# A change to a kernel

A Trainium2 kernel in Tile. Each change is traced through the code before it is run; then its result is given, and at the end why.

## The inputs

From the reference program:

~~~python
D_MODEL = 1024
BATCH = 1
SEQ = 1024
DEPTH = 2
CHUNK = 64
N_MIXERS = 2
N_S5 = (DEPTH + 1) // 2
N_GLA = DEPTH // 2
S5_GROUP = 16
S5_GROUPS = D_MODEL // S5_GROUP
S5_STATE = 64
DT_MIN = 1e-3
DT_MAX = 1e-1
GLA_HEADS = 4
GLA_QK = D_MODEL // 2
GLA_DK = GLA_QK // GLA_HEADS
GLA_DV = D_MODEL // GLA_HEADS
GLA_GATE_RANK = 16
GLA_GATE_TAU = 16.0
GLA_IN = 2 * GLA_QK + D_MODEL + GLA_GATE_RANK + D_MODEL
D_FF = 4 * D_MODEL
EPS = 1e-6
kernel_name = "chunk_causal_s5_gla_hybrid"
~~~

The reference program's inputs, by name, type and shape:

~~~text
x: float32 [1, 1024, 1024]
c: float32 [1, 1024]
w_ada: float32 [2, 1024, 6144]
b_ada: float32 [2, 6144]
norm_mix: float32 [2, 1024]
norm_mlp: float32 [2, 1024]
s5_a_re: float32 [1, 64, 64]
s5_a_im: float32 [1, 64, 64]
s5_log_dt: float32 [1, 64]
s5_b_re: float32 [1, 64, 64, 16]
s5_b_im: float32 [1, 64, 64, 16]
s5_c_re: float32 [1, 64, 16, 64]
s5_c_im: float32 [1, 64, 16, 64]
s5_d: float32 [1, 1024]
s5_w_glu: float32 [1, 1024, 2048]
gla_w_in: float32 [1, 1024, 3088]
gla_w_gate2: float32 [1, 16, 512]
gla_b_gate: float32 [1, 512]
gla_g_norm: float32 [1, 1024]
gla_w_out: float32 [1, 1024, 1024]
w_ff1: float32 [2, 1024, 4096]
w_ff2: float32 [2, 4096, 1024]
norm_final: float32 [1024]
~~~

## The kernel

This version passes the check below. Parts that the changes do not touch are left out, as marked.

~~~python
import math
from contextlib import ExitStack
import concourse.bass as bass
import concourse.tile as tile
from concourse import mybir
from concourse.masks import make_identity
from concourse._compat import with_exitstack
F32 = mybir.dt.float32
F32R = mybir.dt.float32r
I32 = mybir.dt.int32
AF = mybir.ActivationFunctionType
ALU = mybir.AluOpType
PSUM = bass.MemoryType.PSUM
DRAM = bass.MemoryType.DRAM
P = 128
L = 1024
D = 1024
KT = D // P
NT = L // P
FF = 4096
TAU = 8
WCOL = 1056
MAGIC = 12582912.0
EPS = 1e-6
PI = math.pi
TWO_PI = 6.283185
def _split12(v):
    m, e = math.frexp(v)
    return math.ldexp(round(math.ldexp(m, 12)), e - 12)
INV2PI = 1.0 / (2.0 * PI)
INV_A = _split12(INV2PI)
INV_B = _split12(INV2PI - INV_A)
INV_C = INV2PI - INV_A - INV_B
@with_exitstack
def trunk_kernel(ctx, tc, x, c, w_ada, b_ada, norm_mix, norm_mlp, s5_a_re, s5_a_im, s5_log_dt, s5_b_re, s5_b_im,
                 s5_c_re, s5_c_im, s5_d, s5_w_glu, gla_w_in, gla_w_gate2, gla_b_gate, gla_g_norm, gla_w_out,
                 w_ff1, w_ff2, norm_final, out, stop=None):
    nc = tc.nc
    V, S, G, T = nc.vector, nc.scalar, nc.gpsimd, nc.tensor
    cp = ctx.enter_context(tc.tile_pool(name="cp", bufs=1))
    dp = ctx.enter_context(tc.tile_pool(name="dp", bufs=1, space=DRAM))
    ps = ctx.enter_context(tc.tile_pool(name="ps", bufs=1, space=PSUM))
    wp = ctx.enter_context(tc.tile_pool(name="wp", bufs=1))
    def tt(out, a, b, op, e=None):
        (e or V).tensor_tensor(out=out, in0=a, in1=b, op=op)
    def stt(out, a, s, b, op0, op1):
        V.scalar_tensor_tensor(out=out, in0=a, scalar=s, in1=b, op0=op0, op1=op1)
    def ts(out, a, s1, op0, s2=None, op1=None, e=None):
        kw = {} if op1 is None else {"op1": op1}
        (e or V).tensor_scalar(out=out, in0=a, scalar1=s1, scalar2=s2, op0=op0, **kw)
    def act(out, a, f, **kw):
        S.activation(out=out, in_=a, func=f, **kw)
    def f32(ap):
        return ap.bitcast(F32)
    def bank(tag="mm"):
        return ps.tile([P, 512], F32, tag=tag, name=tag, bufs={"mm": 6, "tp": 2}[tag])
    def stg():
        return pools["st"].tile([P, WCOL], F32, tag="stg", name="stg", bufs=3)
    def stage(src, view=None):
        t = stg()[:, :1024]
        nc.sync.dma_start(out=t if view is None else view(t), in_=src)
        return t
    WSEQ = ["wa"] * 4 + ["mp"] * 5 + ["wa"] * 11 + (["wb"] + ["wa"] * 4) * 5 + ["wa"] * 3
    def wpair():
        pool = WSEQ.pop(0)
        nb = {"wa": 4, "mp": 5, "wb": 1}[pool]
        return [pools[pool].tile([P, WCOL], F32R, tag=t, name=t, bufs=nb) for t in ("wh", "wl")]
    def wsplit(src, view=None, n=1024):
        if src is None:
            s = stg()
            for v, p in view:
                nc.sync.dma_start(out=v(s[:, :n]), in_=p)
            view = None
        else:
            s = stage(src, view)
        h, l = wpair()
        split(h[:, :n], l[:, :n], s[:, :n])
        return (h, l) if view is None else (view(h[:, :n]), view(l[:, :n]))
    def split(h, l, s):
        act(h, s, AF.Copy)
        tt(l, s, f32(h), ALU.subtract)
    def wk():
        return wp.tile([P, 1024], F32, tag="wk", name="wk", bufs=3)
    def row(src, tag="row", bufs=3, pool="ww"):
        t = pools[pool].tile([P, 1024], F32, tag=tag, name="row", bufs=bufs)
        nc.sync.dma_start(out=t, in_=src.to_broadcast([P, 1024]))
        return t
    pools = {}
    def openp(name, side):
        pools[name] = tc.alloc_tile_pool(name=name, bufs=1, side=side, reuse_waits="tile")
        return pools[name]
    def close(*names):
        for n in names:
            pools[n].release()
    zp = openp("zp", "right")
    spb = openp("spb", "right")
    openp("st", "left")
    sp = openp("sp", "left")
    ident = cp.tile([P, P], F32, name="ident")
    make_identity(nc, ident)
    def const(v, name):
        t = cp.tile([P, 1], F32, name=name)
        G.memset(t, v)
        return t
    k_half = cp.tile([P, 8], F32, name="k_half")
    G.memset(k_half, -0.5)
    k_pi2 = const(PI / 2, "k_pi2")
    def rstd_of(ss, n, r=None):
        r = r if r is not None else wp.tile(list(ss.shape), F32, tag="rs", name="rs", bufs=4)
        ts(r, ss, 1.0 / n, ALU.mult, EPS, ALU.add)
        tt(r, r, k_half[:, :ss.shape[1]], ALU.pow, G)
        return r
    def rms(xt, junk):
        ss = wp.tile([P, 1], F32, tag="ss", name="ss", bufs=4)
        act(junk, xt, AF.Square, accum_out=ss)
        return rstd_of(ss, D)
    modr = [[dp.tile([1, D], F32, name=f"mod{i}_{j}") for j in range(6)] for i in range(2)]
    crow = sp.tile([KT, P], F32, name="crow")
# ... lines 119 to 121 left out
    csil = cp.tile([P, KT], F32, name="csil")
    act(csil, ct_ps[:, :KT], AF.Silu)
    csb = sp.tile([P, KT, 32], F32, name="csb")
    V.tensor_copy(out=csb, in_=csil.unsqueeze(2).to_broadcast([P, KT, 32]))
    ones = cp.tile([P, 32], F32, name="ones")
    G.memset(ones, 1.0)
    def ada_sum(l, j):
        acc = pools["ww"].tile([P, 1024], F32, tag="nrow", name="adacc", bufs=1)
        for kt in range(KT):
            w = stage(w_ada[l, kt * P:(kt + 1) * P, 1024 * j:1024 * (j + 1)])
            if kt == 0:
                ts(acc, w, csil[:, 0:1], ALU.mult)
            else:
                stt(acc, w, csil[:, kt:kt + 1], acc, ALU.mult, ALU.add)
        return acc
    def ada_row(l, j, acc):
        bt = wk()[:32, :]
        nc.sync.dma_start(out=bt, in_=b_ada[l:l + 1, 1024 * j:1024 * (j + 1)].to_broadcast([32, 1024]))
        for q in range(2):
            pst = bank()
            T.matmul(pst[:32, :], ones, acc[:, 512 * q:512 * (q + 1)], start=True, stop=True)
            tt(bt[:, 512 * q:512 * q + 512], pst[:32, :], bt[:, 512 * q:512 * q + 512], ALU.add)
        nc.sync.dma_start(out=modr[l][j], in_=bt[0:1, :])
    def gscale(i, j, norm):
        g = row(modr[i][j])
        n = row(norm, tag="nrow", bufs=1)
        stt(g, g, 1.0, n, ALU.add, ALU.mult)
        return g
    def norm_T(h, xt, g, sh, evac, order=(0, 1)):
        r = rms(xt, h)
        stt(h, xt, r, g, ALU.mult, ALU.mult)
        tt(h, h, sh, ALU.add, G)
        for q in order:
            pt = bank("tp")
            for k in range(4):
                T.transpose(pt[:, P * k:P * k + P], h[:, P * (4 * q + k):P * (4 * q + k + 1)], ident)
            evac(q, pt.rearrange("p (k t) -> p k t", k=4))
    def mm3(pst, ah, al, bh, bl, first, last, **kw):
        T.matmul(pst, ah, bh, start=first, stop=False, **kw)
        T.matmul(pst, ah, bl, start=False, stop=False, **kw)
        T.matmul(pst, al, bh, start=False, stop=last, **kw)
    x0 = x[0].rearrange("(c t) d -> c t d", t=TAU)
    def big():
        return wp.tile([P, NT, D], F32, tag="big", name="big", bufs=1)
    xb = big()
    NG2 = 32
    NB = 3
    NU = 3
    prow = sp.tile([96, P], F32, name="prow")
    nc.sync.dma_start(out=prow[0:32, :], in_=s5_a_re[0].rearrange("(q r) p -> q (r p)", r=2))
    nc.sync.dma_start(out=prow[32:64, :], in_=s5_a_im[0].rearrange("(q r) p -> q (r p)", r=2))
    ldt = sp.tile([96, 2], F32, name="ldt")
# ... lines 174 to 176 left out
    drow = sp.tile([8, P], F32, name="drow")
    nc.sync.dma_start(out=drow, in_=s5_d[0:1, :].rearrange("o (b d) -> (o b) d", d=P))
    Eb = [spb.tile([P, 2, 4, 2, P], F32, name=f"Eb{i}") for i in range(NB)]
# ... lines 180 to 187 left out
    arow = sp.tile([24, P], F32, name="arow")
# ... lines 189 to 191 left out
    for kt in range(KT):
        for t in ((0, 1) if kt == 0 else (kt + 1,) if kt + 1 < TAU else ()):
            nc.sync.dma_start(out=xb[:, 7 - t, :], in_=x0[:, t, :])
        for hf in range(2):
# ... lines 196 to 198 left out
            elif n < 12:
                w = zp.tile([P, 1024], F32, tag="pz", name="wada", bufs=9)
            elif n == 15:
                w = spb.tile([P, 2, 4, P], F32, tag="LBT", name="LBT", bufs=NB).rearrange("p i q k -> p (i q k)")
            else:
                w = spb.tile([P, 8, P], F32, tag="U", name="U", bufs=NU).rearrange("p g k -> p (g k)")
# ... lines 205 to 208 left out
    par = sp.tile([P, 3, NG2], F32, name="par")
    act(par, pt[:, :96].rearrange("p (a q) -> p a q", a=3), AF.Copy)
    ar, ai, ld = par[:, 0, :], par[:, 1, :], par[:, 2, :]
    BT = sp.tile([P, NG2, 2, 16], F32, name="BT")
    CT = sp.tile([P, NG2, 2, 16], F32, name="CT")
# ... lines 214 to 222 left out
    dexp = sp.tile([8, 2, 4, 32], F32, name="dexp")
    G.memset(dexp, 0.0)
    dcol = sp.tile([P, 2, 8], F32, name="dcol")
# ... lines 226 to 230 left out
    mask = sp.tile([P, 16], F32, name="mask")
    V.tensor_reduce(out=mask, in_=ident.rearrange("k (q x) -> k x q", q=4)[:, 0:16, :], op=ALU.add,
                    axis=mybir.AxisListType.X)
    kd = dp.tile([8, 32, 8, 240], F32, name="kd")
    Ksb = [sp.tile([P, 2, 240], F32, name=f"Ks{i}") for i in range(2)]
# ... lines 236 to 243 left out
    def small(shape, dt=F32):
        n_s[0] += 1
        return sp.tile(shape, dt, name=f"s{n_s[0]}")
    def rnd(a):
        k = small(list(a.shape))
        ts(k, a, MAGIC, ALU.add)
        ts(k, k, MAGIC, ALU.subtract)
        return k
# ... lines 252 to 282 left out
    m8 = spb.tile(sh1, F32, name="m8")
# ... lines 284 to 344 left out
    def tmp(tag="tmp"):
        return (spb if tag == "tmp" else sp).tile([P, 512], F32, tag=tag, name=tag, bufs=6 if tag == "tmp" else 3)
    def cmul(orr, oi, a_r, a_i, b_r, b_i, view, e=None, tag="tmp"):
        for o, p, q, op in ((orr, b_r, b_i, ALU.subtract), (oi, b_i, b_r, ALU.add)):
            t0, t1 = view(tmp(tag)), view(tmp(tag))
            tt(t0, a_r, p, ALU.mult, e)
            tt(t1, a_i, q, ALU.mult, e)
            tt(o, t0, t1, op, e)
# ... lines 353 to 358 left out
    Ln = small([P, 8, NG2])
    ts(Ln, Lr[:, 0:8, :], -1.0, ALU.mult)
    BB = sp.tile([P, NG2, 3, 16], F32, name="BB")
    fsh = [P, NG2, 16]
    def inputs():
        cmul(BB[:, :, 0, :], BB[:, :, 1, :],
             fr[:, 0, :].unsqueeze(2).to_broadcast(fsh), fr[:, 1, :].unsqueeze(2).to_broadcast(fsh),
             BT[:, :, 0, :], BT[:, :, 1, :], lambda t: t.rearrange("p (q h) -> p q h", h=16))
        act(BB[:, :, 2, :], BB[:, :, 0, :], AF.Copy)
    pt = bank("tp")
    T.transpose(pt[:, :24], arow, ident[:24, :24])
    acol = small([P, 24])
    act(acol, pt[:, :24], AF.Copy)
    mask8 = small([P, 8])
    V.tensor_reduce(out=mask8, in_=ident.rearrange("k (g h) -> k g h", g=8), op=ALU.add, axis=mybir.AxisListType.X)
    sel = small([P, 8, 16])
    V.tensor_reduce(out=sel[:, 0, :], in_=ident.rearrange("k (g h) -> k h g", g=8), op=ALU.add,
                    axis=mybir.AxisListType.X)
    V.tensor_copy(out=sel[:, 1:8, :], in_=sel[:, 0:1, :].to_broadcast([P, 7, 16]))
    cF = small([P, 16])
    cC = small([P, 8])
    for i in range(16):
        G.memset(cF[:, i:i + 1], 8.0 * i)
    for i in range(8):
        G.memset(cC[:, i:i + 1], 128.0 * i)
    def phases(cc, n):
        sh = [P, NG2, n]
        a = small(sh)
        ccb = cc.unsqueeze(1).to_broadcast(sh)
        tt(a, thi.unsqueeze(2).to_broadcast(sh), ccb, ALU.mult)
        k = tmp()[:, :NG2 * n].rearrange("p (q n) -> p q n", n=n)
        ts(k, a, MAGIC, ALU.add)
        ts(k, k, MAGIC, ALU.subtract)
        tt(a, a, k, ALU.subtract)
        tt(k, tlo.unsqueeze(2).to_broadcast(sh), ccb, ALU.mult)
        tt(a, a, k, ALU.add)
        return a
    ph_ = {}
    rot = {}
    def rotation(b):
        sh = [P, 4, 8, 16]
        rt = zp.tile([P, 2, 512], F32, tag="pz", name="rot", bufs=9)
        a = tmp()
        a4 = a.rearrange("p (q c f) -> p q c f", q=4, c=8)
        tt(a4, ph_[8][:, 4 * b:4 * b + 4, :].unsqueeze(3).to_broadcast(sh),
           ph_[16][:, 4 * b:4 * b + 4, :].unsqueeze(2).to_broadcast(sh), ALU.add)
        k = tmp()
        ts(k, a, MAGIC, ALU.add)
        ts(k, k, MAGIC, ALU.subtract)
        tt(a, a, k, ALU.subtract)
        yield
        act(rt[:, 1, :], a, AF.Sin, scale=TWO_PI)
        act(rt[:, 0, :], a, AF.Abs)
        act(rt[:, 0, :], rt[:, 0, :], AF.Sin, scale=-TWO_PI, bias=k_pi2)
        rot[b] = rt
    zt, UU, LT, TB, XX = {}, {}, {}, {}, {}
    def feed(b, tag="tp"):
        un = wk().rearrange("p (g k) -> p g k", g=8)
        tt(un.rearrange("c g (t h) -> c t g h", h=16),
           xb[:, :, P * b:P * b + P].rearrange("c t (g h) -> c t g h", h=16),
           rs.unsqueeze(2).unsqueeze(3).to_broadcast([P, 8, 8, 16]), ALU.mult, G)
        pts = []
        for g8 in range(8):
            if g8 % 4 == 0:
                pts.append(bank(tag))
            T.transpose(pts[-1][:, P * (g8 % 4):P * (g8 % 4) + P], un[:, g8, :], ident)
        yield
        U = spb.tile([P, 8, P], F32, tag="U", name="U", bufs=NU)
        for g8 in range(8):
            act(U[:, g8, :], pts[g8 // 4][:, P * (g8 % 4):P * (g8 % 4) + P], AF.Identity,
                scale=gs[:, 1, g8, b:b + 1], bias=gs[:, 0, g8, b:b + 1])
        UU[b] = U
    def run(steps):
        for _ in steps:
            pass
    v4 = lambda t: t.rearrange("p (q k h) -> p q k h", q=4, k=8)
    def tab_e(b):
        qs = slice(4 * b, 4 * b + 4)
        sh = [P, 4, 8, 16]
        E = stg()[:, :1024].rearrange("p (i q k) -> p i q k", i=2, q=4)
        Lq = [t[:, 0:8, qs].rearrange("p k q -> p q k").unsqueeze(3).to_broadcast(sh) for t in (Lr, Li, Ln)]
        Cq = [CT[:, qs, i, :].unsqueeze(2).to_broadcast(sh) for i in range(2)]
        t = [tmp() for _ in range(4)]
        for tx, a_, b_ in ((t[0], Cq[0], Lq[0]), (t[1], Cq[1], Lq[1]), (t[2], Cq[1], Lq[2]), (t[3], Cq[0], Lq[1])):
            tt(v4(tx), a_, b_, ALU.mult)
        Ef = E.rearrange("p i q k -> p i (q k)")
        yield
        tt(Ef[:, 0, :], t[0], t[1], ALU.subtract, G)
        tt(Ef[:, 1, :], t[2], t[3], ALU.subtract, G)
        yield
        eb = Eb[b % NB]
        for r in range(2):
            rr = slice(64 * r, 64 * r + 64)
            act(eb[rr, :, :, r, :], E[rr], AF.Copy)
    def tab_lb(b):
        qs = slice(4 * b, 4 * b + 4)
        sh = [P, 4, 8, 16]
        Rq = [t[:, 1:9, qs].rearrange("p k q -> p q k").unsqueeze(3).to_broadcast(sh) for t in (Lr, Li)]
        Bq = [BB[:, qs, i, :].unsqueeze(2).to_broadcast(sh) for i in range(2)]
        LB = stg()[:, :1024].rearrange("p (i q k) -> p i q k", i=2, q=4)
        LBf = LB.rearrange("p i q (k h) -> p i q k h", k=8)
        cmul(LBf[:, 0], LBf[:, 1], Bq[0], Bq[1], Rq[0], Rq[1], v4, G, 'tmpg')
        LBT = spb.tile([P, 2, 4, P], F32, tag="LBT", name="LBT", bufs=NB)
        for i in range(2):
            pt = bank("tp")
            for q in range(4):
                T.transpose(pt[:, P * q:P * q + P], LB[:, i, q, :], ident)
            act(LBT[:, i].rearrange("p q k -> p (q k)"), pt, AF.Copy)
        LT[b] = LBT
    def tab_k(b):
        q0 = 4 * b
        eb = Eb[b % NB]
        Kp = bank("tp")
        for q in range(4):
            for i in range(2):
                T.matmul(Kp[32 * q:32 * q + 32, 0:256], BB[:, q0 + q, i:i + 2, :].rearrange("p i h -> p (i h)"),
                         eb[:, i, q].rearrange("p r k -> p (r k)"), start=(i == 0), stop=(i == 1))
        Kv = Kp[:, 0:256].rearrange("p (r k) -> p r k", r=2)
        Ks = Ksb[b % 2][:, :, 112:240]
        act(Ks[:, :, 16:], Kv[:, :, 16:], AF.Copy)
        for r in range(2):
            stt(Ks[:, r, 0:16], mask, dcol[:, r, b:b + 1], Kv[:, r, 0:16], ALU.mult, ALU.add)
        for r in range(2):
            nc.sync.dma_start(out=kd[b].rearrange("x (q r) k -> r q x k", r=2)[r], in_=Ksb[b % 2][:, r, :])
        Tb = spb.tile([P, 8, P], F32, tag="Tb", name="Tb", bufs=NB)
        k0 = kd[b, 0:16, :, 0:P]
        nc.sync.dma_start(out=Tb, in_=bass.AP(k0.tensor, k0.offset, [[16, TAU]] + [list(v) for v in k0.ap]))
        TB[b] = Tb
    def states(b):
        U, LBT = UU[b], LT[b]
        qs = slice(4 * b, 4 * b + 4)
        Sp = [bank(), bank()]
        for q in range(4):
            for i in range(2):
                for r in range(2):
                    T.matmul(Sp[i][64 * r:64 * r + 64, P * q:P * q + P], LBT[:, i, q, 64 * r:64 * r + 64],
                             U[:, 2 * q + r, :], start=True, stop=True)
        cs_, sn_ = rot[b][:, 0, :], rot[b][:, 1, :]
        W = spb.tile([P, 2, 512], F32, tag="W", name="W", bufs=1)
        t = [tmp() for _ in range(4)]
        tt(t[0], Sp[0], cs_, ALU.mult)
        tt(t[1], Sp[1], sn_, ALU.mult)
        tt(t[2], Sp[1], cs_, ALU.mult)
        tt(t[3], Sp[0], sn_, ALU.mult)
        tt(W[:, 0, :], t[0], t[1], ALU.add)
        tt(W[:, 1, :], t[2], t[3], ALU.subtract)
        R8 = spb.tile([P, 4, P], F32, tag="R8", name="R8", bufs=1)
        act(R8, m8[:, qs].unsqueeze(2).to_broadcast([P, 4, P]), AF.Copy)
        G.memset(R8[:, :, 0:1], 0.0)
        for i in range(2):
            V.tensor_tensor_scan(out=W[:, i, :], data0=R8.rearrange("p q c -> p (q c)"), data1=W[:, i, :],
                                 initial=0.0, op0=ALU.mult, op1=ALU.add)
        X = spb.tile([P, 2, 4, P], F32, tag="X", name="X", bufs=2)
        G.memset(X[:, :, :, 0:1], 0.0)
        vc = lambda a: a.rearrange("p (q c) -> p q c", q=4)[:, :, 0:127]
        t = [tmp() for _ in range(4)]
        tt(t[0], W[:, 0, :], cs_, ALU.mult)
        tt(t[1], W[:, 1, :], sn_, ALU.mult)
        tt(t[2], W[:, 1, :], cs_, ALU.mult)
        tt(t[3], W[:, 0, :], sn_, ALU.mult)
        tt(X[:, 0, :, 1:], vc(t[0]), vc(t[1]), ALU.subtract)
        XX[b] = X
        return V.tensor_tensor(out=X[:, 1, :, 1:], in0=vc(t[2]), in1=vc(t[3]), op=ALU.add)
    def output(b):
        U, Tb, X, eb = UU[b], TB[b], XX[b], Eb[b % NB]
        Yp = [bank(), bank()]
        for q in range(4):
            y = Yp[q // 2][:, 256 * (q % 2):256 * (q % 2) + 256]
            for r in range(2):
                T.matmul(y[:, P * r:P * r + P], U[:, 2 * q + r, :], Tb[:, 2 * q + r, :],
                         start=(q % 2 == 0 and r == 0), stop=False)
        for q in range(4):
            y = Yp[q // 2][:, 256 * (q % 2):256 * (q % 2) + 256]
            for i in range(2):
                T.matmul(y, X[:, i, q, :], eb[:, i, q].rearrange("p r k -> p (r k)"), start=False,
                         stop=(q % 2 == 1 and i == 1))
        z = zp.tile([P, 8, P], F32, tag="pz", name="z", bufs=9)
        zv = z.rearrange("c t (m g h) -> c m g t h", m=2, h=16)
        for m in range(2):
            ins = S.activation(out=zv[:, m], in_=Yp[m].rearrange("c (g t h) -> c g t h", g=4, t=8),
                               func=AF.Gelu_apprx_tanh)
        zt[b] = z
        return ins
    ss = small([P, 8])
    def squares(ts_):
        for t in ts_:
            act(wk(), xb[:, t, :], AF.Square, accum_out=ss[:, t:t + 1])
    with tc.manual_schedule(engines={mybir.EngineType.DVE, mybir.EngineType.Activation, mybir.EngineType.Pool}):
        inputs()
        squares((7, 6))
        e0 = tab_e(0)
        next(e0)
        ph_[16] = phases(cF, 16)
        ph_[8] = phases(cC, 8)
        e1 = tab_e(1)
        next(e1)
        tab_lb(0)
        squares((5,))
        next(e0)
        next(e0, None)
        squares((4, 3))
        run(rotation(0))
        tab_lb(1)
        squares((2,))
        rs = small([P, 8])
        run(rotation(1))
        next(e1)
        r2 = rotation(2)
        next(r2)
        squares((1, 0))
        rstd_of(ss, D, rs)
        f0 = feed(0, "mm")
        next(f0)
        mrow = tmp()
        act(mrow, abk, AF.Copy)
        pt = bank("tp")
        for k in range(4):
            T.transpose(pt[:, P * k:P * k + P], mrow[:, P * k:P * k + P], ident)
        mc = small([P, 2, 8])
        tt(mc.rearrange("p j (i k) -> p (j i) k", k=4), pt.rearrange("p (k i x) -> p i k x", k=4, x=32)[:, :, :, 0],
           acol[:, 0:16].rearrange("p (i k) -> p i k", k=4), ALU.add)
        stt(mc[:, 1, :], mc[:, 1, :], 1.0, acol[:, 16:24], ALU.add, ALU.mult)
        mx = small([P, 2, 8, 8])
        tt(mx, mc.unsqueeze(2).to_broadcast([P, 2, 8, 8]),
           mask8.unsqueeze(1).unsqueeze(3).to_broadcast([P, 2, 8, 8]), ALU.mult)
        pt = bank("tp")
        T.matmul(pt[:, 0:128], sel.rearrange("p t h -> p (t h)"), mx.rearrange("p i g b -> p (i g b)"), start=True,
                 stop=True)
        gs = small([P, 2, 8, 8])
        act(gs.rearrange("p i g b -> p (i g b)"), pt[:, 0:128], AF.Copy)
        next(f0, None)
        next(e1, None)
        next(r2, None)
    tab_k(0)
    run(feed(1))
    tab_k(1)
    for b in range(3, 8):
        run(rotation(b))
    def glu_weights(j, k2s=range(4)):
        wg = []
        for k2 in k2s:
            src = s5_w_glu[0, 2 * k2 * P:(2 * k2 + 2) * P, :].rearrange("(k p) (v n) -> p k v n", p=P, v=2)
            h, l = wsplit(None, [(lambda a, k=k: a.rearrange("p (k v n) -> p k v n", k=2, v=2)[:, k],
                                  src[:, k, :, 256 * j:256 * j + 256]) for k in range(2)])
            wg += [(h[:, 512 * k:512 * k + 512], l[:, 512 * k:512 * k + 512]) for k in range(2)]
        return wg
    for b in range(8):
        last = states(b)
        if b > 0:
            output(b - 1)
        if b + 2 < 8:
            run(feed(b + 2))
            run(tab_e(b + 2))
            tab_lb(b + 2)
            tab_k(b + 2)
        if b == 5:
            sp.release()
            openp("wa", "left")
    with tc.issue_after(last.ins):
        wg = glu_weights(0, range(3))
    last = output(7)
    with tc.issue_after(last.ins):
        wg += glu_weights(0, (3,))
    if stop == "z":
        for b in range(8):
            nc.sync.dma_start(out=out[0].rearrange("(c t) d -> c t d", t=8)[:, :, P * b:P * b + P], in_=zt[b])
        spb.release()
        zp.release()
        for n in ("wa", "st"):
            pools[n].release()
        return
    spb.release()
    openp("ww", "left")
    openp("hp", "left")
    def hT():
        return [[pools["hp"].tile([P, 4, KT, P], F32R, tag="hT", name="hT", bufs=4) for _ in range(2)] for _ in range(2)]
    zT = hT()
    def ztrans(t):
        for q in range(2):
            pt = bank("tp")
            for k in range(4):
                T.transpose(pt[:, P * k:P * k + P], zt[4 * q + k][:, t, :], ident)
            split(zT[t // 4][0][:, t % 4, 4 * q:4 * q + 4, :], zT[t // 4][1][:, t % 4, 4 * q:4 * q + 4, :],
                   pt.rearrange("p (k t) -> p k t", k=4))
    def wset(src):
        w = []
        for k2 in range(4):
            w.append(wsplit(src[2 * k2 * P:(2 * k2 + 2) * P].rearrange("(k p) n -> p k n", p=P),
                            lambda a: a.rearrange("p (k n) -> p k n", k=2)))
        return [(w[kt // 2][0][:, kt % 2, :], w[kt // 2][1][:, kt % 2, :]) for kt in range(KT)]
    def tok_mm(pst, hT_, t, w, cs=slice(None)):
        hh, hl = (hT_[t // 4][i][:, t % 4] for i in range(2))
        for kt in range(KT):
            mm3(pst, hh[:, kt, :], hl[:, kt, :], w[kt][0][:, cs], w[kt][1][:, cs], kt == 0, kt == KT - 1)
    xs1 = dp.tile([L, D], F32, name="xs1")
    def put(hT_, t):
        def evac(q, src):
            ks = slice(4 * q, 4 * q + 4)
            split(hT_[t // 4][0][:, t % 4, ks, :], hT_[t // 4][1][:, t % 4, ks, :], src)
        return evac
    def first_half(side):
        br = openp("br", side)
        return [[br.tile([P, 4, 512], F32R, name=f"{n}{q + 1}1") for n in "hl"] for q in range(2)]
    def second_half(side):
        return openp("rw", side).tile([P, 2, 4, 512], F32, name="raw")
    def put_block(R, t, xv, g, sh):
        tk = slice(P * (t % 4), P * (t % 4) + P)
        def evac(q, src):
            if t < 4:
                split(R[q][0][:, :, tk], R[q][1][:, :, tk], src)
            elif q:
                act(R[2][:, 1, :, tk], src, AF.Copy)
            else:
                tt(R[2][:, 0, :, tk], src, R[2][:, 1, :, tk], ALU.subtract)
        norm_T(stg()[:, :1024], xv, g, sh, evac, (0, 1) if t < 4 else (1, 0))
    def put_natural(hT_, t):
        def evac(q, src):
            ks = slice(4 * q, 4 * q + 4)
            for hf in range(2):
                v = [hT_[hf][i].rearrange("p T k (c t) -> p t k T c", t=TAU)[:, t, ks] for i in range(2)]
                split(v[0], v[1], src[:, :, 64 * hf:64 * hf + 64].rearrange("p k (T c) -> p k T c", c=16))
        return evac
    ztrans(0)
    ztrans(1)
    held = [pools["ww"].tile([P, 1024], F32, tag="row", name="held", bufs=3) for _ in range(2)]
    def gated(t, js, u):
        tt(u, u, gt1[:, js], ALU.mult)
        xv = xb[:, 7 - t, js]
        tt(xv, xv, u, ALU.add)
    ADA = [(0, 2), (1, 0), (0, 3), (0, 4), (0, 5), (1, 1), (1, 2), (1, 3), (1, 4), (1, 5)]
    for j in range(4):
        if j > 0:
            wg = glu_weights(j)
        js = slice(256 * j, 256 * j + 256)
        for t in range(NT):
            pst = bank()
            tok_mm(pst, zT, t, wg)
            if j == 0:
                if t + 2 < NT:
                    ztrans(t + 2)
                sg = held[t // 4][:, 256 * (t % 4):256 * (t % 4) + 256]
            else:
                sg = pools["ww"].tile([P, 256], F32, tag="sg", name="sg", bufs=3)
            if j < 3 and t in (1, 5):
                acc = ada_sum(*ADA[0])
            if j < 3 and t in (3, 7):
                ada_row(*ADA.pop(0), acc)
            act(sg, pst[:, 256:], AF.Sigmoid)
            tt(sg, pst[:, 0:256], sg, ALU.mult)
            if j > 0:
                gated(t, js, sg)
            if j == 3:
                xv = xb[:, 7 - t, :]
                if stop == "xa0":
                    nc.sync.dma_start(out=out[0].rearrange("(c t) d -> c t d", t=TAU)[:, t, :], in_=xv)
                    continue
                put_block(R, t, xv, g2, sh2)
        if j == 0:
            zp.release()
            openp("mp", "right")
            gt1 = row(modr[0][2])
            for t in range(NT):
                gated(t, js, held[t // 4][:, 256 * (t % 4):256 * (t % 4) + 256])
        if j == 2:
            g2 = gscale(0, 4, norm_mlp[0:1, :])
            sh2 = row(modr[0][3])
            pools["mp"].release()
            R = first_half("right") + [second_half("right")]
    close("hp", "ww", "wa", "st")
    if stop == "xa0":
        close("rw", "br")
        return
    NFB = FF // (2 * P)
    def mlp(i, R, xt, lay, keep, turn, finish):
        op = {}
        for n, side, tags, pad in lay:
            openp(n, side)
            if pad:
                G.memset(pools[n].tile([P, pad], F32, name="pad"), 0.0)
            for tg in tags:
                op[tg] = pools[n].tile([P, 4, 512], F32R, name=tg) if tg != "gt2" else row(modr[i][5], "gt2", 1, n)
        gt2 = op["gt2"]
        B11, B21, r12, r22 = R[0], R[1], R[2][:, 0], R[2][:, 1]
        B22, T1, T2, T3 = ((op["h" + k], op["l" + k]) for k in ("22", "1", "2", "3"))
        def rot(tag, shape, n):
            return pools[tag].tile(shape, F32R, tag=tag, name=tag, bufs=n)
        def load_a(b):
            R01 = []
            for k in range(2):
                r = wk().rearrange("p (k i f) -> p k i f", k=4, i=2)
                nc.sync.dma_start(out=r.rearrange("p k i f -> p k (i f)"),
                                  in_=w_ff1[i].rearrange("(k p) f -> p k f", p=P)[:, 4 * k:4 * k + 4,
                                                                                 256 * b:256 * b + 256])
                R01.append(r)
            r0, r1 = R01
            s = wk().rearrange("p (k i f) -> p k i f", k=4, i=2)
            if b == 0:
                tt(s, r0, r1, ALU.add, G)
            else:
                tt(s[:, :, 0], r0[:, :, 1], r1[:, :, 1], ALU.add, G)
                tt(s[:, :, 1], s[:, :, 0], r0[:, :, 0], ALU.subtract, G)
                tt(r0[:, :, 1], r0[:, :, 1], r0[:, :, 0], ALU.subtract, G)
            parts = []
            for r, tag, n in ((r0, "pA", 4), (r1, "pA", 4), (s, "pS", 3)):
                h, l = (rot(tag, [P, 4, 2, P], n) for _ in range(2))
                split(h, l, r)
                parts += [(h[:, :, k], l[:, :, k]) for k in range(2)]
            if b > 0:
                tt(r1[:, :, 0], r1[:, :, 0], s[:, :, 1], ALU.subtract, G)
                d = rot("pS", [P, 2, 4, P], 3)
                split(d[:, 0], d[:, 1], r1[:, :, 0])
                parts.append((d[:, 0], d[:, 1]))
            return parts
        def load_w2(f):
            r = wk()
            nc.sync.dma_start(out=r, in_=w_ff2[i, P * f:P * f + P, :])
            tt(r, r, gt2, ALU.mult, G)
            h, l = (rot("w2", [P, 1024], 4) for _ in range(2))
            split(h, l, r)
            return h, l
        def prod(pst, a, b, first, last):
            for k in range(4):
                mm3(pst, a[0][:, k], a[1][:, k], b[0][:, k, :], b[1][:, k, :], first and k == 0, last and k == 3,
                    skip_group_check=True)
        def activate(a2, c, sq):
            if c is sq:
                stt(sq, c, 0.0, c, ALU.max, ALU.mult)
            else:
                act(sq, c, AF.Relu)
                stt(sq, c, 0.0, sq, ALU.max, ALU.mult)
            split(a2[:, :512], a2[:, 512:], sq)
        A = load_a(0)
        for t in range(4):
            tk = slice(P * t, P * t + P)
            for (h, l), r in ((B22, r22), (T3, r12)):
                split(h[:, :, tk], l[:, :, tk], r[:, :, tk])
        def sums():
            halves = [(slice(None), slice(2 * k, 2 * k + 2)) for k in range(2)]
            for s in halves:
                tt(r12[s], f32(B11[0])[s], r12[s], ALU.subtract)
# ... lines 799 to 804 left out
            T4 = [pt.tile([P, 4, 512], F32R, name=n) for n in ("h4", "l4")]
# ... lines 806 to 812 left out
        for b in range(NFB):
# ... lines 814 to 856 left out
            else:
                A = load_a(b + 1)
# ... lines 859 to 875 left out
    def qweights(f):
        src = gla_w_in[0].rearrange("(k p) f -> p k f", p=P)[:, :, P * f:P * f + P]
        view = lambda a: a.rearrange("p (k f) -> p k f", k=KT)
        if f == 3:
            wq.append(wsplit(src, view))
            return
        h, l = (v[:, :1024] for v in wpair())
        r = wk()
        nc.sync.dma_start(out=view(r), in_=src)
        split(h, l, r)
        wq.append((view(h), view(l)))
    def turn0():
        close("pt", "br")
        for n in ("hp", "ww", "wa"):
            openp(n, "right")
        hG.append(hT())
        rows1["g"] = gscale(1, 1, norm_mix[1:2, :])
        rows1["s"] = row(modr[1][0])
        openp("nk", "right")
    def fin0(t, xv):
        if stop == "xb0":
            nc.sync.dma_start(out=out[0].rearrange("(c t) d -> c t d", t=TAU)[:, t, :], in_=xv)
            return
        nc.sync.dma_start(out=xs1.rearrange("(c t) d -> c t d", t=TAU)[:, t, :], in_=xv)
        norm_T(pools["nk"].tile([P, 1024], F32, tag="nk", name="nk", bufs=4), xv, rows1["g"], rows1["s"], put_natural(hG[0], t))
        if 1 <= t < 4:
            qweights(t - 1)
# ... lines 903 to 914 left out
    NH = 4
    qT = mp.tile([P, NH, L], F32, name="qT")
# ... lines 917 to 924 left out
    mir = mp.tile([P, P + 2], F32R, name="mir")
    act(mir, mi[:, :P + 2], AF.Copy)
    m1, ind = mir[:, :P], mir[:, P:P + 2]
    w2a = mp.tile([17, 512], F32, name="w2a")
    nc.sync.dma_start(out=w2a[0:16, :], in_=gla_w_gate2[0])
    nc.sync.dma_start(out=w2a[16:17, :], in_=gla_b_gate[0:1, :])
    w_in = gla_w_in[0]
    def queries(f, hf, th=None):
        w = wq[f]
        n = 512 if th is None else 256
        pst = bank()
        for kt in range(KT):
            hv = [hG[hf][i][:, :, kt, :] for i in range(2)]
            qo = qT[:, f, 512 * hf:512 * hf + 512]
            if th is not None:
                hv = [v.rearrange("p T (c t) -> p T c t", t=TAU)[:, :, :, 4 * th:4 * th + 4] for v in hv]
                qo = qo.rearrange("p (c t) -> p c t", t=TAU)[:, :, 4 * th:4 * th + 4]
            mm3(pst[:, :n], w[0][:, kt, :], w[1][:, kt, :], hv[0], hv[1], kt == 0, kt == KT - 1)
        act(qo, pst[:, :n] if th is None else pst[:, :n].rearrange("p (c t) -> p c t", t=4), AF.Copy,
            scale=float(P) ** -0.5)
    for th in range(2):
# ... lines 946 to 960 left out
    for k2 in range(4):
        parts = []
        for j in range(2):
            for o, n, c0 in ((0, 256, 512 + 256 * j), (256, 8, 2048 + 8 * j)):
                parts.append((lambda a, o=o, n=n, j=j: a.rearrange("p (k m) -> p k m", k=2)[:, :, 264 * j + o:264 * j + o + n],
                              w_in[2 * k2 * P:2 * k2 * P + 2 * P, c0:c0 + n].rearrange("(k p) n -> p k n", p=P)))
        h, l = wsplit(None, parts, 1056)
        wkk += [(h[:, 528 * k:528 * k + 528], l[:, 528 * k:528 * k + 528]) for k in range(2)]
    qweights(3)
    gn = row(gla_g_norm[0:1, :])
    kz = [mp.tile([P, 2, 512], F32, name=f"kz{i}") for i in range(2)]
    for i in range(2):
        G.memset(kz[i], 0.0)
    kcs = pools["ww"].tile([P, 1024], F32, tag="nrow", name="kcs", bufs=1)
    gls, gTs, e1s, decs = {}, {}, {}, {}
    def keys(t, j):
        if j == 0:
            gls[t] = mp.tile([P, 16], F32, tag="gl", name="gl", bufs=2)
        pst = bank()
        tok_mm(pst[:, 0:264], hG, t, wkk, slice(264 * j, 264 * j + 264))
        act(gls[t][:, 8 * j:8 * j + 8], pst[:, 256:264], AF.Copy)
        act(kcs[:, 512 * (t % 2) + 256 * j:512 * (t % 2) + 256 * j + 256], pst[:, 0:256], AF.Copy)
    def ranks(t):
        pt = bank("tp")
        T.transpose(pt[:16, :P], gls.pop(t), ident)
        gT = gTs[t] = mp.tile([17, P], F32, tag="gT", name="gT", bufs=2)
        G.memset(gT, 1.0)
        act(gT[0:16, :], pt[:16, :P], AF.Copy)
    def gate(t):
        zp_ = bank("tp")
        T.matmul(zp_, gTs.pop(t), w2a, start=True, stop=True)
        e1 = wk()[:, :512]
        act(e1, zp_, AF.Abs)
        act(e1, e1, AF.Exp, scale=-1.0)
        act(e1, e1, AF.Ln, bias=1.0)
        stt(e1, zp_, 0.0, e1, ALU.min, ALU.subtract)
        er = e1s[t] = pools["ww"].tile([P, 2, 512], F32R, tag="row", name="er", bufs=3)
        split(er[:, 0], er[:, 1], e1)
    def decay(t):
        er = e1s.pop(t)
# ... lines 1001 to 1009 left out
        dec = decs[t] = mp.tile([P, NH, 2], F32, tag="dec", name="dec", bufs=3)
        act(dec, ge[:, 0:8].rearrange("p (h c) -> p h c", h=NH), AF.Exp, scale=1.0 / 16.0)
        for c2 in range(2):
            cr = slice(64 * c2, 64 * c2 + 64)
            tt(kz[t % 2][cr, c2, :], kcs[cr, 512 * (t % 2):512 * (t % 2) + 512], ek[cr, :], ALU.mult)
    Ss = [None]
    def states(t):
        dec = decs.pop(t)
        Sc = []
        for c2 in range(2):
            S_new = mp.tile([P, NH, 256], F32, tag="S", name="S", bufs=2)
            for hp2 in range(2):
# ... lines 1022 to 1026 left out
                for hh in range(2):
                    h = 2 * hp2 + hh
                    if Ss[0] is None:
                        act(S_new[:, h, :], kvp[:, 256 * hh:256 * hh + 256], AF.Copy)
                    else:
# ... lines 1032 to 1036 left out
    def attend(t, Sc):
# ... lines 1038 to 1043 left out
        ssq = wp.tile([P, NH], F32, tag="ss4", name="ss4", bufs=2)
        for h in range(NH):
            o_h = op[h // 2][:, 256 * (h % 2):256 * (h % 2) + 256]
            act(pools["ww"].tile([P, 256], F32, tag="sg", name="sg", bufs=3), o_h, AF.Square, accum_out=ssq[:, h:h + 1])
# ... lines 1048 to 1053 left out
    def outgate(j, t):
        if t == 0:
            wr[j] = wset(w_in[:, 2064 + 512 * j:2576 + 512 * j])
        js = slice(512 * j, 512 * j + 512)
        pst = bank()
        tok_mm(pst, hG, t, wr[j])
        sr = wk()[:, :512]
        act(sr, pst, AF.Silu)
        tt(vo[:, t, js], vo[:, t, js], sr, ALU.mult)
# ... lines 1063 to 1098 left out
    R = first_half("left")
# ... lines 1100 to 1133 left out
    def turn1():
        rowf["n"] = row(norm_final.unsqueeze(0), "gt2", 1, "g")
    def fin1(t, xv):
        o = wk()
        r = rms(xv, o)
        stt(o, xv, r, rowf["n"], ALU.mult, ALU.mult)
        nc.sync.dma_start(out=out[0, P * t:P * t + P, :], in_=o)
# ... lines 1141 to 1143 left out
_INS = ['x', 'c', 'w_ada', 'b_ada', 'norm_mix', 'norm_mlp', 's5_a_re', 's5_a_im', 's5_log_dt', 's5_b_re', 's5_b_im',
        's5_c_re', 's5_c_im', 's5_d', 's5_w_glu', 'gla_w_in', 'gla_w_gate2', 'gla_b_gate', 'gla_g_norm', 'gla_w_out',
        'w_ff1', 'w_ff2', 'norm_final']
_OUTS = [((1, 1024, 1024), 'float32')]
def kernel(**inputs):
# ... lines 1149 to 1155 left out
    for name in _INS:
# ... lines 1157 to 1160 left out
        args.append(nc.dram_tensor(f"in_{name}_dram", a.shape, _mybir.dt.from_np(a.dtype), kind="ExternalInput").ap())
    for i, (shape, dtype) in enumerate(_OUTS):
        dt = _mybir.dt.from_np(_np.dtype(dtype))
        args.append(nc.dram_tensor(f"out_{i}_dram", shape, dt, kind="ExternalOutput").ap())
# ... lines 1165 to 1170 left out
~~~

## The check

Each version is built for the chip and then run in the instruction-level simulator with its race detector on. The run must end, and the outputs must be finite and agree with the reference within bounds. A version can fail by a data race, a semaphore race, a deadlock, NaN or inf, wrong values, a read of memory that it has not written, or a refusal by the build. The simulator fills memory that was never written with NaN and refuses most reads of bytes that still belong to an earlier tile. Tile gives a tile its slot at its first write; tiles of one tag take their slots in the order in which the code first writes them, while other ready work may be reordered; a deadlock over slots is found when the kernel is built. The race detector takes semaphore waits and drains, with what follows from them, as order. Queue order serves between TensorE's matmuls and transposes, except in the row-tile case below; on another engine it does not order a compute instruction's write after an earlier compute instruction's read, whatever the distance. It also counts as data races, when nothing orders them, two engines on one PSUM bank and 32-partition quadrant, reads included; two matmuls from different row tiles of one tiling mode into one bank and quadrant; and two Pool instructions in which different Q7 cores both read or both write the same 16 partitions, the cores being counted from each operand's start partition. A wait on an engine's compute instruction covers its earlier compute instructions. Most reads of SBUF or PSUM bytes last written under another tensor's name are refused, padding included.

## Change 1, to the kernel above

~~~diff
--- before.py
+++ after.py
@@ -556,24 +556,29 @@
         squares((5,))
         next(e0)
         next(e0, None)
-        squares((4, 3))
+        squares((4,))
+        tab_k(0)
+        squares((3,))
         run(rotation(0))
-        tab_lb(1)
+        next(e1)
         squares((2,))
+        run(rotation(1))
+        squares((1, 0))
         rs = small([P, 8])
-        run(rotation(1))
-        next(e1)
-        r2 = rotation(2)
-        next(r2)
-        squares((1, 0))
         rstd_of(ss, D, rs)
+        next(e1, None)
         f0 = feed(0, "mm")
         next(f0)
+        tab_lb(1)
+        run(rotation(2))
+        run(rotation(3))
         mrow = tmp()
         act(mrow, abk, AF.Copy)
         pt = bank("tp")
         for k in range(4):
             T.transpose(pt[:, P * k:P * k + P], mrow[:, P * k:P * k + P], ident)
+        r4 = rotation(4)
+        next(r4)
         mc = small([P, 2, 8])
         tt(mc.rearrange("p j (i k) -> p (j i) k", k=4), pt.rearrange("p (k i x) -> p i k x", k=4, x=32)[:, :, :, 0],
            acol[:, 0:16].rearrange("p (i k) -> p i k", k=4), ALU.add)
@@ -585,15 +590,15 @@
         T.matmul(pt[:, 0:128], sel.rearrange("p t h -> p (t h)"), mx.rearrange("p i g b -> p (i g b)"), start=True,
                  stop=True)
         gs = small([P, 2, 8, 8])
+        next(r4, None)
         act(gs.rearrange("p i g b -> p (i g b)"), pt[:, 0:128], AF.Copy)
         next(f0, None)
-        next(e1, None)
-        next(r2, None)
-    tab_k(0)
-    run(feed(1))
-    tab_k(1)
-    for b in range(3, 8):
-        run(rotation(b))
+        f1 = feed(1)
+        next(f1)
+        tab_k(1)
+        for b in (5, 6, 7):
+            run(rotation(b))
+        next(f1, None)
     def glu_weights(j, k2s=range(4)):
         wg = []
         for k2 in k2s:
~~~

### Trace

1. The diff, hunk by hunk.
   - `squares((4, 3))` is split and `tab_k(0)` comes between: one "tp" bank, `Ksb[0]`, `kd[0]`, a `Tb` tile.
   - `next(e1)` moves ahead of `squares((2,))`; `rotation(1)` and `squares((1, 0))` then precede `rs`.
   - `next(e1, None)` moves to just before `feed(0, "mm")`; `tab_lb(1)` now follows `next(f0)`, and rotations 2 and 3 run whole. Tags: stg, tmpg, tmp, pz, LBT, "tp".
   - `r4 = rotation(4)` is split around the `mc`/`mx`/`gs` work.
   - After `next(f0, None)`, still inside `tc.manual_schedule`: `f1 = feed(1)`, `next(f1)`, `tab_k(1)`, rotations 5 to 7, `next(f1, None)`. Tags: wk, "tp", U, Tb, tmp, pz. Formerly `tab_k(0)`, `run(feed(1))`, `tab_k(1)` and rotations 3 to 7 stood outside the block.

2. `tab_k(0)` early: are its inputs written?
   - It reads `BB[:, q0 + q, i:i + 2, :]`, and `inputs()`, the block's first call, writes BB's planes 0, 1 and 2.
   - It reads `Eb[0]`, whose blocks are written by `act(eb[rr, :, :, r, :], E[rr], AF.Copy)` in the third segment of `e0`, reached by `next(e0, None)` before it. The remaining blocks of Eb are filled, if at all, in left-out lines, ahead of the block in both versions.
   - `mask` is reduced from `ident` earlier; `dcol` and the margins of `Ksb` belong to left-out lines that also stand earlier.
   - The bank: `tab_lb(0)` takes two "tp" banks, each copied out by an `act(LBT...)` earlier in the ACT order. Kp therefore gets a freed bank, and its own readers (one ACT copy, two DVE `stt`) follow at once. Nothing later is needed to free it, so this place closes.

3. The generator `e1`. Segments: DVE products; two Pool subtractions; ACT copies. The three calls are `next(e1)` before `tab_lb(0)`, `next(e1)` after `rotation(0)`, and `next(e1, None)` after `rstd_of`. All three run, so `Eb[1]` is written before `tab_k(1)`.
   - Slots of "tmp" (6): `e0` holds four and `e1` wants four more, so two of its products wait for the Pool subtractions of `e0`. Those stand on Pool after `tab_lb(0)`, which uses 'tmpg' and needs no result of `e1`. DVE resumes. `rotation(0)` takes two slots, and `e1`'s four are freed by the Pool subtractions called before `rotation(1)`. No cycle arises.

4. Slots of "stg" (3). First writes inside the block come in the order LB(0), E(0), E(1), LB(1). LB(1) is the fourth and needs LB(0), last read by PE transposes whose banks ACT empties in `tab_lb(0)`. E(1) needs only the earlier staging tile gone. Formerly LB(1) came before E(1); the swap makes no wait on a later instruction.

5. Rotations 2, 3 and 4. Their inputs `ph_[8]` and `ph_[16]` are set before. `rt` takes a "pz" slot; the `wada` tiles with n < 12 use the same 9 slots. Their consuming lines are left out; the eight rotations fit in nine slots, provided that those tiles are consumed without help from later block instructions. The split r4 holds `a` in one "tmp" slot beside `mrow`: far below six. `next(r4, None)` runs its ACT part before `gs` is copied. Closed.

6. `feed(0, "mm")`. Its two transposed banks come from tag "mm" (6 slots), so while they wait for `gs`, the "tp" pair stays free. In that interval "tp" serves `tab_lb(1)` (two banks, copied out by ACT), the `mrow` transposes (read by DVE for `mc`) and the `sel` matmul (read by ACT into `gs`). Each reader precedes the next but one user in its engine's order. Then `next(f0, None)` reads the "mm" banks with `gs` ready.

7. `f1 = feed(1)` has no tag argument, and the definition is `def feed(b, tag="tp")`. The bank function gives `bufs={"mm": 6, "tp": 2}`. Does `next(f1)` leave a "tp" bank for `tab_k(1)`?
   - In the loop over g8, `if g8 % 4 == 0: pts.append(bank(tag))` fires at g8 = 0 and g8 = 4: two banks. Transposes 0 to 3 fill the first, 4 to 7 the second, so both "tp" slots are taken.
   - Their only readers are `act(U[:, g8, :], pts[g8 // 4]..., AF.Identity, ...)` after the `yield`. These are traced only by `next(f1, None)`, the block's last line.
   - Between the two, `tab_k(1)` does `Kp = bank("tp")`, and its matmuls are Kp's first write. Kp is the third live tile of a two-slot tag, and tiles of one tag are first written in code order, so it cannot overtake `pts[0]` or `pts[1]`.

8. Could the ACT reads of `pts` run ahead of `tab_k(1)`? The lines are within `with tc.manual_schedule(engines={mybir.EngineType.DVE, mybir.EngineType.Activation, mybir.EngineType.Pool})`; Activation is named, so its written order is taken as kept. That order is:
   - the copy `act(Ks[:, :, 16:], Kv[:, :, 16:], AF.Copy)` of `tab_k(1)`;
   - the nine Sin and Abs activations of rotations 5 to 7;
   - the eight U activations that free `pts`.
   
   The Trainium skill's TensorE page also gives ScalarE a strict FIFO queue, so the chip would not reorder them either.

9. The cycle, link by link: ACT's Ks copy waits for the Kp matmuls; the Kp matmuls wait for a "tp" slot; `pts[0]` is released only after its four U activations (g8 = 0 to 3); those stand behind the Ks copy on ACT. PE is not among the manual engines, but moving PE instructions supplies no third bank. Six "mm" banks plus two "tp" banks are the eight banks which the Trainium skill's PSUM page gives per partition, and Kp asks for tag "tp".
   - In the former code `run(feed(1))` ran both segments before `tab_k(1)`, outside the block, so the cycle was absent.

10. Remaining places. The U slot for feed(1) is one of three and needs no later block instruction visible here. `un` for feed(1) is one of three "wk" tiles; the squares' tiles are written by ACT alone and earlier. The outer loop calls `tab_k(b + 2)` after a whole `run(feed(b + 2))`, so it does not repeat the pattern.

11. Weighing. The moved reads all have earlier writers, and no new unordered access appears. The slot cycle of steps 7 to 9 follows from printed lines and holds however PE is ordered. It would be met when the schedule is built, ahead of any simulation. The forecast is a deadlock over the "tp" banks between `feed(1)` and `tab_k(1)`; the remaining doubt is whether the manual block fixes the ACT order as its name says.

Verdict before the run: it deadlocks (chance of passing: 5 in 100).

### Result

The version deadlocked.

~~~text
DeadlockException: Deadlock detected!
Tile X_1075 (needed by I-1076, InstMemset from kernel.py::512) is waiting for a slot of tag 'X' (without tag= or offset=, a tile's tag is its name) of pool 'spb' (bufs=2); all of that tag's slots are held by X_814, X_934.
Tile R8_929 (needed by I-930, InstActivation from kernel.py::52) is waiting for a slot of tag 'R8' (without tag= or offset=, a tile's tag is its name) of pool 'spb' (bufs=1); all of that tag's slots are held by R8_809.
Tile tmpg_867 (needed by I-869, InstTensorTensor from kernel.py::45) is waiting for a slot of tag 'tmpg' (without tag= or offset=, a tile's tag is its name) of pool 'sp' (bufs=3); all of that tag's slots are held by tmpg_861, tmpg_862, tmpg_866.
Tile tp_724 (needed by I-725, InstMatmult from kernel.py::474) is waiting for a slot of tag 'tp' (without tag= or offset=, a tile's tag is its name) of pool 'ps' (bufs=2); all of that tag's slots are held by tp_714, tp_719.
Tile wk_1249 (needed by I-1250, InstTensorTensor from kernel.py::45) is waiting for a slot of tag 'wk' (without tag= or offset=, a tile's tag is its name) of pool 'wp' (bufs=3); all of that tag's slots are held by wk_1108, wk_826, wk_967.
If the tiles on a line above must be live at the same time, raise bufs= for their tag or give some of them another tag.
  line 1170, in kernel: with _tile.TileContext(nc, schedule_with_timeline_sim=True) as tc:
~~~

## Trying a fix

Steps 7 to 9 found it: `tp_724`, wanted by the matmult `I-725` from kernel.py::474, is Kp of `tab_k(1)`; its holders `tp_714` and `tp_719` are `feed(1)`'s two banks. The repair must supply banks outside "tp"; "mm" has six slots, as `feed(0, "mm")` already uses.

~~~diff
--- before.py
+++ after.py
@@ -594,5 +594,5 @@
         act(gs.rearrange("p i g b -> p (i g b)"), pt[:, 0:128], AF.Copy)
         next(f0, None)
-        f1 = feed(1)
+        f1 = feed(1, "mm")
         next(f1)
         tab_k(1)
~~~

With its transposes in two "mm" banks, `feed(1)` leaves the "tp" pair to `tab_k(1)`, so the Ks copy can run and ACT reaches the U activations. The "mm" banks of `feed(0)` are read earlier in ACT's order, and those of `states(0)` are first written later, so six slots should suffice. The waits on X, R8, tmpg and wk look like consequences. A wait on "pz" behind left-out readers is the remaining risk. Chance of passing: 85 in 100.

The patched version passed the check.

The patched version passed, so the whole block now fits its slots. No deadlock over "pz" was reported, and the waits on X, R8, tmpg and wk went with the cycle, as the forecast read them. The patch cures the fault and keeps every hunk of the change; it gives up two "mm" banks until `next(f1, None)`. Banks outside "tp" were not the only repair, as the try has it: running both halves of `feed(1)` before `tab_k(1)` would also break this cycle. The try's count of "mm" banks also leaves out `abk`, whose definition is in left-out lines; there it rests on the pass. The loop runs `feed(b + 2)` whole, so no other place needs mending. The patched version was not run on a chip.

## Why change 1 failed

The rule is that a slot of a tag is free again only after the last use of its tile, so nothing that a kept order puts ahead of that use may depend on a request past the tag's count. The count of two comes from `bufs={"mm": 6, "tp": 2}[tag]`, the kept ACT order from `tc.manual_schedule`. Before the change, `run(feed(1))` finished both halves before `tab_k(1)`, and both stood outside the block.

On a chip. The build stops while the instructions are being ordered, so no program exists and nothing reaches a chip.

The trace in hindsight. The forecast was right. Step 7 decided it by counting the held "tp" banks against a third request, and steps 8 and 9 closed the cycle through the ACT order. Step 8 assumed that the block keeps the written ACT order ("is taken as kept"); the result fits that. Step 5 rested on left-out lines for the `wada` tiles; no message names a wait on tag 'pz', and the patched version passed with those rotations unchanged. The passing build likewise met no deadlock over the "tmp" slots of step 3 or the "stg" slots of step 4. The trace named no second fault, and the runs showed none.

To carry over. When a generator that fills PSUM banks before its `yield` is split around other work inside a manually ordered block, count the banks it holds across the gap against its tag's slots, and check that the reads that free them do not stand, in a kept order, behind work that needs more banks of that tag than are left. The same count holds for SBUF tiles.
